# Output-projection residual stored by feature block instead of by token tile, with the first layer norm's transposes, split-weight engine choice and feature-split copy adjusted to match

A Trainium2 kernel in Tile, reviewed for correctness before it was run.

## The reference

~~~python
import math
import jax, jax.numpy as jnp
from jax import lax
import numpy as np
D_MODEL = 1024
BATCH = 1
SEQ = 1024
DEPTH = 1
DEC_BATCH = 8
DEC_SEQ = 1
PAST_LEN = 8192
PAGE_SIZE = 128
N_M_HEADS = 4
M_HEAD_DIM = D_MODEL // N_M_HEADS
M_WIDTH = N_M_HEADS * M_HEAD_DIM
CHUNK = 64
POOL_WINDOWS = (2, 4, 8, 16)
N_POOL_GROUPS = len(POOL_WINDOWS)
POOL_GROUP_DIM = D_MODEL // N_POOL_GROUPS
POOL_WIDTH = N_POOL_GROUPS * POOL_GROUP_DIM
POOL_BUF = max(POOL_WINDOWS) - 1
N_MEM = 256
N_X_HEADS = 4
X_HEAD_DIM = D_MODEL // N_X_HEADS
X_WIDTH = N_X_HEADS * X_HEAD_DIM
D_FF = ((8 * D_MODEL // 3 + 127) // 128) * 128
CONV_WIDTH = 3
N_BRANCH = 3
ALPHA = (2.0 * DEPTH) ** 0.25
BETA = (8.0 * DEPTH) ** -0.25
LN_EPS = 1e-5
NEG = -1e30
IN_SPLITS = (M_WIDTH, M_WIDTH, M_WIDTH, M_WIDTH, N_M_HEADS, N_M_HEADS, POOL_WIDTH, X_WIDTH, N_BRANCH * D_MODEL)
IN_WIDTH = sum(IN_SPLITS)
IN_OFFSETS = tuple(int(v) for v in np.cumsum(IN_SPLITS)[:-1])
F_GATE_OFF = 4 * M_WIDTH + N_M_HEADS
kernel_name = "hybrid_mlstm_pool_memxattn_step"
def layer_norm(x, g, b):
    xf = x.astype(jnp.float32)
    mu = jnp.mean(xf, axis=-1, keepdims=True)
    var = jnp.mean(jnp.square(xf - mu), axis=-1, keepdims=True)
    return ((xf - mu) * lax.rsqrt(var + LN_EPS) * g.astype(jnp.float32) + b.astype(jnp.float32)).astype(x.dtype)
def mlstm_chunkwise(q, k, v, ig, lf, C0, n0, m0):
    B, L, H, Dk = q.shape
    f32 = jnp.float32
    Lc = min(CHUNK, L)
    nc = -(-L // Lc)
    pad = nc * Lc - L
    q = q.astype(f32)
    k = k.astype(f32) * (Dk ** -0.5)
    v = v.astype(f32)
    ig = ig.astype(f32)
    lf = lf.astype(f32)
    if pad:
        p4 = ((0, 0), (0, pad), (0, 0), (0, 0))
        p3 = ((0, 0), (0, pad), (0, 0))
        q, k, v = jnp.pad(q, p4), jnp.pad(k, p4), jnp.pad(v, p4)
        ig = jnp.pad(ig, p3, constant_values=NEG)
        lf = jnp.pad(lf, p3)
    def to_chunks(t):
        return jnp.moveaxis(t.reshape((B, nc, Lc) + t.shape[2:]), 1, 0)
    causal = jnp.tril(jnp.ones((Lc, Lc), dtype=bool))[None, :, :, None]
    def step(carry, inp):
        C, n, m = carry
        qc, kc, vc, ic, fc = inp
        b = jnp.cumsum(fc, axis=1)
        a = ic - b
        mt = b + jnp.maximum(m[:, None, :], lax.cummax(a, axis=1))
        inter = jnp.exp(m[:, None, :] + b - mt)
        logd = a[:, None, :, :] + b[:, :, None, :] - mt[:, :, None, :]
        dmat = jnp.exp(jnp.where(causal, logd, NEG))
        s = jnp.einsum('bthd,bshd->btsh', qc, kc) * dmat
        num = jnp.einsum('btsh,bshd->bthd', s, vc) + inter[..., None] * jnp.einsum('bthd,bhde->bthe', qc, C)
        den = jnp.sum(s, axis=2) + inter * jnp.einsum('bthd,bhd->bth', qc, n)
        h = num / jnp.maximum(jnp.abs(den), jnp.exp(-mt))[..., None]
        mL = mt[:, -1]
        bL = b[:, -1]
        ws = jnp.exp(a + bL[:, None] - mL[:, None])
        decay = jnp.exp(m + bL - mL)
        kw = kc * ws[..., None]
        C_new = decay[..., None, None] * C + jnp.einsum('bshd,bshe->bhde', kw, vc)
        n_new = decay[..., None] * n + jnp.sum(kw, axis=1)
        return (C_new, n_new, mL), h
    (C, n, m), h = lax.scan(step, (C0.astype(f32), n0.astype(f32), m0.astype(f32)),
                            tuple(to_chunks(t) for t in (q, k, v, ig, lf)))
    h = jnp.moveaxis(h, 0, 1).reshape(B, nc * Lc, H, Dk)[:, :L]
    return h, C, n, m
def pool_mix(u, buf, pos0, w_pool, pool_scale):
    B, L, _ = u.shape
    P = POOL_BUF
    ext = jnp.concatenate([buf.astype(u.dtype), u], axis=1)
    extf = ext.astype(jnp.float32)
    cs = jnp.concatenate([jnp.zeros((B, 1, POOL_WIDTH), jnp.float32), jnp.cumsum(extf, axis=1)], axis=1)
    pos = pos0 + jnp.arange(L, dtype=jnp.int32)
    outs = []
    for g, w in enumerate(POOL_WINDOWS):
        lo, hi = g * POOL_GROUP_DIM, (g + 1) * POOL_GROUP_DIM
        wsum = cs[:, P + 1:P + 1 + L, lo:hi] - cs[:, P + 1 - w:P + 1 - w + L, lo:hi]
        cnt = jnp.minimum(w, pos + 1).astype(jnp.float32)[None, :, None]
        outs.append(wsum / cnt - extf[:, P:, lo:hi])
    d = jnp.stack(outs, axis=2).astype(u.dtype)
    y = jnp.einsum('blgc,gce->blge', d, w_pool).reshape(B, L, POOL_WIDTH) * pool_scale
    return y, ext[:, -P:]
def mem_kv(mem, w_kv):
    B = mem.shape[0]
    kv = (mem @ w_kv).reshape(B, N_MEM, 2, N_X_HEADS, X_HEAD_DIM)
    return kv[:, :, 0], kv[:, :, 1]
def mem_xattn(xq, mk, mv, w_x_out):
    B, L, _ = xq.shape
    q = xq.reshape(B, L, N_X_HEADS, X_HEAD_DIM).astype(jnp.float32)
    s = jnp.einsum('blhd,bmhd->bhlm', q, mk.astype(jnp.float32)) * (X_HEAD_DIM ** -0.5)
    p = jax.nn.softmax(s, axis=-1)
    o = jnp.einsum('bhlm,bmhd->blhd', p, mv.astype(jnp.float32)).astype(xq.dtype)
    return o.reshape(B, L, X_WIDTH) @ w_x_out
def conv_ffn(x, buf, w_up, conv_w, conv_b, w_down):
    L = x.shape[1]
    hup = x @ w_up
    ext = jnp.concatenate([buf.astype(hup.dtype), hup], axis=1)
    c = ext[:, 0:L] * conv_w[0] + ext[:, 1:L + 1] * conv_w[1] + ext[:, 2:L + 2] * conv_w[2] + conv_b
    a, b = jnp.split(c, 2, axis=-1)
    return (jax.nn.gelu(a) * b) @ w_down, ext[:, -(CONV_WIDTH - 1):]
def trunk_layer(x, mk, mv, C0, n0, m0, pbuf, cbuf, pos0,
                w_in, b_in, mh_g, w_m_out, w_pool, pool_scale, w_x_out, w_o,
                ln1_g, ln1_b, w_up, conv_w, conv_b, w_down, ln2_g, ln2_b):
    B, L, _ = x.shape
    proj = x @ w_in + b_in
    q, k, v, o, ig, fg, u, xq, gates = jnp.split(proj, IN_OFFSETS, axis=-1)
    hs = lambda t: t.reshape(B, L, N_M_HEADS, M_HEAD_DIM)
    lf = jax.nn.log_sigmoid(fg.astype(jnp.float32))
    ht, C, n, m = mlstm_chunkwise(hs(q), hs(k), hs(v), ig, lf, C0, n0, m0)
    hc = jax.nn.sigmoid(hs(o).astype(jnp.float32)) * ht
    mu = jnp.mean(hc, axis=-1, keepdims=True)
    var = jnp.mean(jnp.square(hc - mu), axis=-1, keepdims=True)
    hn = (hc - mu) * lax.rsqrt(var + LN_EPS) * mh_g.reshape(N_M_HEADS, M_HEAD_DIM).astype(jnp.float32)
    y_m = hn.reshape(B, L, M_WIDTH).astype(x.dtype) @ w_m_out
    y_p, pbuf_new = pool_mix(u, pbuf, pos0, w_pool, pool_scale)
    y_x = mem_xattn(xq, mk, mv, w_x_out)
    g = jax.nn.sigmoid(gates.reshape(B, L, N_BRANCH, D_MODEL))
    mix = (g[:, :, 0] * y_m + g[:, :, 1] * y_p + g[:, :, 2] * y_x) @ w_o
    x = layer_norm(ALPHA * x + mix, ln1_g, ln1_b)
    f, cbuf_new = conv_ffn(x, cbuf, w_up, conv_w, conv_b, w_down)
    x = layer_norm(ALPHA * x + f, ln2_g, ln2_b)
    return (x, C.astype(C0.dtype), n.astype(n0.dtype), m.astype(m0.dtype),
            pbuf_new.astype(pbuf.dtype), cbuf_new.astype(cbuf.dtype))
def setup_inputs(seed: int = 0) -> dict:
    key = jax.random.key(seed)
    ks = iter(jax.random.split(key, 40))
    def nrm(shape, scale):
        return scale * jax.random.normal(next(ks), shape, jnp.float32)
    d = {}
    d['x_prompt'] = nrm((BATCH, SEQ, D_MODEL), 1.0)
    d['mem_prompt'] = nrm((BATCH, N_MEM, D_MODEL), 1.0)
    d['x_sample'] = nrm((DEC_BATCH, DEC_SEQ, D_MODEL), 1.0)
    d['cache_mem_k'] = nrm((DEPTH, DEC_BATCH, N_MEM, N_X_HEADS, X_HEAD_DIM), 1.0)
    d['cache_mem_v'] = nrm((DEPTH, DEC_BATCH, N_MEM, N_X_HEADS, X_HEAD_DIM), 1.0)
    d['state_C'] = nrm((DEPTH, DEC_BATCH, N_M_HEADS, M_HEAD_DIM, M_HEAD_DIM), 1.0)
    d['state_n'] = nrm((DEPTH, DEC_BATCH, N_M_HEADS, M_HEAD_DIM), 1.0)
    d['state_m'] = nrm((DEPTH, DEC_BATCH, N_M_HEADS), 1.0)
    d['state_pool'] = nrm((DEPTH, DEC_BATCH, POOL_BUF, POOL_WIDTH), 1.0)
    d['state_conv'] = nrm((DEPTH, DEC_BATCH, CONV_WIDTH - 1, 2 * D_FF), 1.0)
    d['ln_in_g'] = 1.0 + nrm((D_MODEL,), 0.02)
    d['ln_in_b'] = nrm((D_MODEL,), 0.02)
    d['w_in'] = nrm((DEPTH, D_MODEL, IN_WIDTH), D_MODEL ** -0.5)
    b_in = nrm((DEPTH, IN_WIDTH), 0.02)
    d['b_in'] = b_in.at[:, F_GATE_OFF:F_GATE_OFF + N_M_HEADS].add(jnp.linspace(3.0, 6.0, N_M_HEADS))
    d['mh_g'] = 1.0 + nrm((DEPTH, M_WIDTH), 0.02)
    d['w_m_out'] = nrm((DEPTH, M_WIDTH, D_MODEL), M_WIDTH ** -0.5)
    d['w_pool'] = nrm((DEPTH, N_POOL_GROUPS, POOL_GROUP_DIM, POOL_GROUP_DIM), POOL_GROUP_DIM ** -0.5)
    d['pool_scale'] = 1.0 + nrm((DEPTH, POOL_WIDTH), 0.02)
    d['w_mem_kv'] = nrm((DEPTH, D_MODEL, 2 * X_WIDTH), D_MODEL ** -0.5)
    d['w_x_out'] = nrm((DEPTH, X_WIDTH, D_MODEL), X_WIDTH ** -0.5)
    d['w_o'] = nrm((DEPTH, D_MODEL, D_MODEL), BETA * D_MODEL ** -0.5)
    d['ln1_g'] = 1.0 + nrm((DEPTH, D_MODEL), 0.02)
    d['ln1_b'] = nrm((DEPTH, D_MODEL), 0.02)
    d['w_up'] = nrm((DEPTH, D_MODEL, 2 * D_FF), D_MODEL ** -0.5)
    d['conv_w'] = nrm((DEPTH, CONV_WIDTH, 2 * D_FF), CONV_WIDTH ** -0.5)
    d['conv_b'] = nrm((DEPTH, 2 * D_FF), 0.02)
    d['w_down'] = nrm((DEPTH, D_FF, D_MODEL), BETA * D_FF ** -0.5)
    d['ln2_g'] = 1.0 + nrm((DEPTH, D_MODEL), 0.02)
    d['ln2_b'] = nrm((DEPTH, D_MODEL), 0.02)
    return d
def reference(x_prompt, mem_prompt, x_sample, cache_mem_k, cache_mem_v, state_C, state_n, state_m,
              state_pool, state_conv, ln_in_g, ln_in_b, w_in, b_in, mh_g, w_m_out, w_pool, pool_scale,
              w_mem_kv, w_x_out, w_o, ln1_g, ln1_b, w_up, conv_w, conv_b, w_down, ln2_g, ln2_b):
    dt = x_prompt.dtype
    xp = layer_norm(x_prompt, ln_in_g, ln_in_b)
    xs = layer_norm(x_sample, ln_in_g, ln_in_b)
    pC, pn, pm, ppool, pconv, pmk, pmv = [], [], [], [], [], [], []
    sC, sn, sm, spool, sconv = [], [], [], [], []
    for l in range(DEPTH):
        w = (w_in[l], b_in[l], mh_g[l], w_m_out[l], w_pool[l], pool_scale[l], w_x_out[l], w_o[l],
             ln1_g[l], ln1_b[l], w_up[l], conv_w[l], conv_b[l], w_down[l], ln2_g[l], ln2_b[l])
        mk, mv = mem_kv(mem_prompt, w_mem_kv[l])
        xp, C1, n1, m1, pb1, cb1 = trunk_layer(
            xp, mk, mv,
            jnp.zeros((BATCH, N_M_HEADS, M_HEAD_DIM, M_HEAD_DIM), dt),
            jnp.zeros((BATCH, N_M_HEADS, M_HEAD_DIM), dt),
            jnp.zeros((BATCH, N_M_HEADS), dt),
            jnp.zeros((BATCH, POOL_BUF, POOL_WIDTH), dt),
            jnp.zeros((BATCH, CONV_WIDTH - 1, 2 * D_FF), dt),
            0, *w)
        pC.append(C1); pn.append(n1); pm.append(m1); ppool.append(pb1); pconv.append(cb1)
        pmk.append(mk); pmv.append(mv)
        xs, C2, n2, m2, pb2, cb2 = trunk_layer(
            xs, cache_mem_k[l], cache_mem_v[l], state_C[l], state_n[l], state_m[l],
            state_pool[l], state_conv[l], PAST_LEN, *w)
        sC.append(C2); sn.append(n2); sm.append(m2); spool.append(pb2); sconv.append(cb2)
    return (xp, xs,
            jnp.stack(pC), jnp.stack(pn), jnp.stack(pm), jnp.stack(ppool), jnp.stack(pconv),
            jnp.stack(pmk), jnp.stack(pmv),
            jnp.stack(sC), jnp.stack(sn), jnp.stack(sm), jnp.stack(spool), jnp.stack(sconv))
_first_inputs = setup_inputs
def setup_inputs(seed=0):
    import zlib
    import numpy as np
    out = dict(_first_inputs(seed))
    spreads = {}
    factors = {'cache_mem_k': 2.745,
     'mh_g': 8.0,
     'pool_scale': 8.0,
     'ln1_b': 2.706,
     'conv_b': 6.21,
     'ln2_g': 3.122,
     'ln2_b': 2.739}
    for name, (base, spread) in spreads.items():
        noise = np.random.default_rng([zlib.crc32(name.encode()), seed]).standard_normal(out[name].shape)
        drawn = base * np.exp(spread * noise) if base else spread * noise
        out[name] = __import__('jax').numpy.asarray(drawn.astype(out[name].dtype))
    for name, factor in factors.items():
        out[name] = (out[name] * factor).astype(out[name].dtype)
    return out
_narrow_inputs = setup_inputs
def setup_inputs(seed=0):
    out = dict(_narrow_inputs(seed))
    wider = {'mh_g': 4.34, 'pool_scale': 4.98, 'ln2_g': 3.52, 'ln2_b': 3.51}
    for name, times in wider.items():
        mean = out[name].mean()
        out[name] = (mean + times * (out[name] - mean)).astype(out[name].dtype)
    return out
_drawn_inputs = setup_inputs
def setup_inputs(seed=0):
    import zlib
    import numpy as np
    out = dict(_drawn_inputs(seed))
    spreads = {}
    factors = {}
    for name, (base, spread) in spreads.items():
        noise = np.random.default_rng([zlib.crc32(name.encode()), seed]).standard_normal(out[name].shape)
        drawn = base * np.exp(spread * noise) if base else spread * noise
        out[name] = __import__('jax').numpy.asarray(drawn.astype(out[name].dtype))
    for name, factor in factors.items():
        out[name] = (out[name] * factor).astype(out[name].dtype)
    return out
~~~

## The kernel before

This version passed the check below.

Parts that the change does not touch are left out, as marked.

~~~python
from contextlib import ExitStack
import concourse.bass as bass
import concourse.tile as tile
from concourse import mybir
from concourse.masks import make_identity
from concourse._compat import with_exitstack
F32 = mybir.dt.float32
F32R = mybir.dt.float32r
AF = mybir.ActivationFunctionType
OP = mybir.AluOpType
AX = mybir.AxisListType
D = 1024
T = 1024
NS = 8
TT = T + NS
ALPHA = 2.0 ** 0.25
EPS = 1e-5
FF = 2816
NFF = FF // 128
OFF_G, OFF_U, OFF_XQ, OFF_GATE = 4096, 4104, 5128, 6152
PASSES = (((640, 392), (8, 5, 6, 7)), ((256, 384), (2, 3, 4)), ((0, 256), (0, 1)))
CHUNKS = ((0, 384), (384, 384), (768, 264))
NH = 21
NW = 3
NEG = -1e30
EARLY = 4
PARTS = 2
SHARE = 0.1
AGE = 2.0
GRAIN = 0.6
class Side:
    def __init__(self, lanes):
        self.lanes = [[] for _ in range(lanes)]
        self.credit = [0.0] * lanes
        self.done = set()
    def add(self, lane, name, gen):
        self.lanes[lane].append((name, gen))
    def step(self, i):
# ... lines 39 to 80 left out
def tile_hybrid_step(ctx: ExitStack, tc: tile.TileContext, x_prompt, mem_prompt, x_sample, cache_mem_k,
# ... lines 82 to 88 left out
    cp = ctx.enter_context(tc.tile_pool(name="consts", bufs=1))
    xp = ctx.enter_context(tc.tile_pool(name="xT", bufs=1))
    wp = ctx.enter_context(tc.tile_pool(name="weights", bufs=2))
    hp = ctx.enter_context(tc.tile_pool(name="rows", bufs=NH))
    pp = ctx.enter_context(tc.tile_pool(name="psum", bufs=1, space=bass.MemoryType.PSUM))
    dp = ctx.enter_context(tc.tile_pool(name="scratch", bufs=1, space=bass.MemoryType.DRAM))
    uid = [0]
    def nm(s):
        uid[0] += 1
        return f"{s}_{uid[0]}"
    def H(s, dt=F32):
        return hp.tile([128, TT], dt, tag="h", name=nm(s))
    def PS(s="ps"):
        return pp.tile([128, 512], F32, tag="s", bufs=5, name=nm(s))
    def DR(s, shape):
        return dp.tile(shape, F32, tag=nm(s), name=nm(s))
    def raw_f(t):
        return t.bitcast(F32)
    side = Side(2)
    ident = cp.tile([128, 128], F32, name="ident")
    make_identity(nc, ident)
    cmask = cp.tile([128, 128], F32, name="cmask")
# ... lines 111 to 113 left out
    warm = cp.tile([128, 1], F32, name="warm")
    nc.scalar.activation(warm, ident[:, 0:1], AF.Copy)
    wz = cp.tile([128, 128], mybir.dt.bfloat16, name="wz")
# ... lines 117 to 120 left out
    xhi = xp.tile([128, 8, TT], F32R, name="xhi")
    xlo = xp.tile([128, 8, TT], F32R, name="xlo")
    units = []
    def weight_tile(s, tag, bufs, dt):
        t = wp.tile([128, 1024], dt, tag=tag, bufs=bufs, name=nm(tag)) if s.tile is None else s.tile(dt)
        return t[:, :s.nk * s.w].rearrange("p (k c) -> p k c", k=s.nk)
    def load(s):
        t = H("raw")[:, :1024] if s.early else wp.tile([128, 1024], F32, tag="raw", bufs=2, name=nm("raw"))
        s.raw = t[:, :s.nk * s.w].rearrange("p (k c) -> p k c", k=s.nk)
        nc.sync.dma_start(s.raw, s.src)
    def split_part(s, k):
# ... lines 132 to 135 left out
        ks = slice(k * n, (k + 1) * n)
        nc.scalar.activation(s.hi[:, ks], s.raw[:, ks], AF.Copy)
        (nc.gpsimd if s.pool else nc.vector).tensor_sub(s.lo[:, ks], s.raw[:, ks], raw_f(s.hi[:, ks]))
    def run_units(first_loads):
        order, last_use = [], {}
        for i, u in enumerate(units):
            if isinstance(u.split, Split):
                if u.split not in order:
                    order.append(u.split)
                last_use[u.split] = i
# ... lines 146 to 148 left out
        def load_more(first=0):
            while len(here) < len(order):
                n = len(here)
                s = order[n]
                if n < first or n < min(split + 2, free + NW + 1) or s.early and n < split + EARLY:
                    load(s)
                    here[n] = clock
                else:
                    break
        def tick(us, force=False):
            nonlocal split, part, clock, last
            clock += us
            if split not in here or not (split < free + NW or order[split].tile):
                return
            if not force and (clock - last < space or clock - here[split] < AGE):
                return
            last = clock
# ... lines 166 to 172 left out
        for i, u in enumerate(units):
# ... lines 174 to 180 left out
            tick(0.0)
            if i + 2 < len(units) and units[i + 2].ahead:
                units[i + 2].ahead()
            for c0, n in u.chunks:
                ci = CHUNKS.index((c0, n)) if (c0, n) in CHUNKS else 0
                if u.need:
                    u.need(ci)
                dense += 1
                wide = u.wide and dense % 2
                p = PS("pd") if wide else pp.tile([128, 512], F32, tag="d", bufs=3, name=nm("pd"))
                seq = []
                for k in range(u.nk):
                    xh, xl = u.mov(k, c0, n)
                    wh = u.split.hi[:, k, u.col:u.col + u.m]
                    seq += [(wh, xh), (wh, xl)]
                    if u.split.lo is not None:
                        seq.append((u.split.lo[:, k, u.col:u.col + u.m], xh))
                us = 0.0
                for j, (a, b) in enumerate(seq):
                    nc.tensor.matmul(p[:u.m, :n], lhsT=a, rhs=b, start=j == 0, stop=j == len(seq) - 1)
                    us += u.ratio * max(n, 256) / 2400.0
                    if us >= GRAIN and len(seq) - j > 3:
                        tick(us)
                        side.advance(us)
                        us = 0.0
                post[:] = [g for g in post if next(g, g) is not g]
                g = u.evac(ci, c0, n, p)
                if g:
                    post.append(g)
                tick(us)
                side.advance(us)
            if u.after:
                u.after()
        flush()
    post = []
# ... lines 216 to 227 left out
    def mov_x(k, c0, n):
        return xhi[:, k, c0:c0 + n], xlo[:, k, c0:c0 + n]
    w_in2 = w_in[0]
    rowsA = hp.tile([128, 128], F32, tag="h", name="rowsA")
    rowsB = hp.tile([128, 128], F32, tag="h", name="rowsB")
    rowsC = hp.tile([128, 128], F32, tag="h", name="rowsC")
# ... lines 234 to 239 left out
    def load_x(i):
        xt[i] = H(f"x{i}")
        if i < 8:
            nc.sync.dma_start(xt[i][:, :D], x_prompt[0, i * 128:(i + 1) * 128, :])
        else:
            nc.sync.dma_start(xt[i][:NS, :D], x_sample[:, 0, :])
    def load_rows():
        for dst, src, n in ((0, b_in[0, :4096], 32), (32, b_in[0, OFF_U:], 40), (72, mh_g[0], 8),
# ... lines 248 to 258 left out
    bg = cp.tile([64, 1], F32, name="bg")
    wg = cp.tile([128, 8, 8], F32, name="wg")
    m0 = cp.tile([4, NS], F32, name="m0")
    colA = cp.tile([128, 120], F32, name="colA")
    colB = cp.tile([128, 176], F32, name="colB")
    kbias = cp.tile([128, 8], F32, name="kbias")
# ... lines 265 to 267 left out
    def make_cols():
        p = PS()
        nc.tensor.transpose(p[:, :120], rowsA[:120], ident[:120, :120])
        nc.vector.tensor_copy(colA, p[:, :120])
        nc.vector.tensor_scalar_mul(kbias, colA[:, 8:16], 1.0 / 16.0)
    def make_conv_cols():
        p = PS()
        nc.tensor.transpose(p[:, :88], rowsB[:88], ident[:88, :88])
        nc.tensor.transpose(p[:, 88:176], rowsC[:88], ident[:88, :88])
        nc.vector.tensor_copy(colB, p[:, :176])
    sp = ctx.enter_context(tc.tile_pool(name="small", bufs=4))
    half = cp.tile([128, 1], F32, name="half")
    nc.vector.memset(half, -0.5)
    def ln_stats(parts, n):
        st = sp.tile([128, 2, 6], F32, name=nm("st"), tag="st")
        for i, p in enumerate(parts):
            nc.vector.bn_stats(st[:n, i, :], p)
        return mean_dev(st, len(parts), n)
    def mean_dev(st, parts, n):
        mv = sp.tile([128, 2], F32, name=nm("mv"), tag="mv")
        nc.vector.bn_aggr(mv[:n], st[:n, :parts, :])
        rs = sp.tile([128, 1], F32, name=nm("rs"), tag="rs")
        nc.vector.tensor_scalar_add(rs[:n], mv[:n, 1:2], EPS)
        nc.gpsimd.tensor_tensor(out=rs[:n], in0=rs[:n], in1=half[:n], op=OP.pow)
        return mv, rs
    def normalise(out, src, mv, rs, n):
        nc.vector.tensor_scalar(out, src, mv[:n, 0:1], rs[:n], op0=OP.subtract, op1=OP.mult)
    def minus_mean(mv, rs, n):
        nb = sp.tile([128, 1], F32, name=nm("nb"), tag="nb")
        nc.vector.scalar_tensor_tensor(nb[:n], mv[:n, 0:1], -1.0, rs[:n], op0=OP.mult, op1=OP.mult)
        return nb
    def to_features(rows, c0, n, g0, b0, wait, per=1):
        for f in range(8):
            p = PS()
            for j, (t, m) in enumerate(rows):
                nc.tensor.transpose(p[:, j * 128:j * 128 + m], t[:m, f * 128:(f + 1) * 128], ident[:m, :m])
            tmp = cur[0].tile([128, 392], F32, tag="tmp", bufs=3, name=nm("tmp"))
            nc.scalar.activation(tmp[:, :n], p[:, :n], AF.Identity, bias=colA[:, b0 + f:b0 + f + 1],
                                 scale=colA[:, g0 + f:g0 + f + 1])
            nc.vector.tensor_copy(xhi[:, f, c0:c0 + n], tmp[:, :n])
            nc.vector.tensor_sub(xlo[:, f, c0:c0 + n], tmp[:, :n], raw_f(xhi[:, f, c0:c0 + n]))
            if f % per == per - 1:
                yield wait * per
    def rows_of(t):
        return 128 if t < 8 else NS
    def g_rows_in():
        st = {}
        for i in range(10):
            if i < 9:
                m = rows_of(i)
                st[i] = ln_stats([xt[i][:m, :512], xt[i][:m, 512:D]], m)
            if i:
                m = rows_of(i - 1)
                normalise(xt[i - 1][:m, :D], xt[i - 1][:m, :D], *st[i - 1], m)
                ready.append(i - 1)
            yield 2.8
    def g_ln_in():
        for c, (c0, n) in enumerate(CHUNKS):
            tiles = (3 * c, 3 * c + 1, 3 * c + 2)
            while tiles[-1] not in ready:
                yield 1.0
            yield 2.0
            yield from to_features([(xt.pop(i), rows_of(i)) for i in tiles], c0, n, LIG, LIB, 1.0)
            ready.append(f"in{c}")
    ready = []
    def wait_for(what):
        while what not in ready:
            side.advance(0.5)
    ph = ExitStack()
    cur = [ph.enter_context(tc.tile_pool(name="phase0", bufs=2))]
    def next_phase(name):
        flush()
        ph.close()
        cur[0] = ph.enter_context(tc.tile_pool(name=name, bufs=2))
    def GX(s, bufs=4):
        return cur[0].tile([128, TT], F32, tag="gx", bufs=bufs, name=nm(s))
    def K1(p=128, w=256, dt=F32):
        return cur[0].tile([128, 258], dt, tag="k1", bufs=9, name=nm("k1"))[:p, :w]
    memT = [[H(f"memT{i}{p}", F32R)[:, :1024].rearrange("p (k c) -> p k c", k=4) for i in range(2)]
            for p in "hl"]
    def mem_transposes():
        for k in range(8):
            p = PS()
            for i in range(2):
                nc.tensor.transpose(p[:, i * 128:(i + 1) * 128], memr[i][:, k * 128:(k + 1) * 128], ident)
            a, b = memT[0][k // 4][:, k % 4, :], memT[1][k // 4][:, k % 4, :]
            nc.scalar.activation(a, p[:, :256], AF.Copy)
            nc.vector.tensor_sub(b, p[:, :256], raw_f(a))
    def mov_mem(k, c0, n):
        return memT[0][k // 4][:, k % 4, c0:c0 + n], memT[1][k // 4][:, k % 4, c0:c0 + n]
# ... lines 358 to 360 left out
    def kv_unit(j, split, col):
        f = j % 8
        def evac(ci, c0, n, p):
            if j % 4 == 0:
                kvH[j // 4] = H("kvT")
            t = kvT[j] = kvH[j // 4][:, (j % 4) * 256:(j % 4 + 1) * 256]
            nc.scalar.activation(t, p[:, :256], AF.Copy)
        return Unit(split, col, 8, mov_mem, evac, chunks=((0, 256),))
    def g_kv_rows():
        for w in range(2):
            rows = [H("kvr") for _ in range(2)]
            for f in range(8):
                q = PS()
                t = kvT[8 * w + f]
                for i in range(2):
                    nc.tensor.transpose(q[:, i * 128:(i + 1) * 128], t[:, i * 128:(i + 1) * 128], ident)
                for i in range(2):
                    nc.vector.tensor_copy(rows[i][:, f * 128:(f + 1) * 128], q[:, i * 128:(i + 1) * 128])
                if not w:
                    nc.sync.dma_start(ktD[f // 2][:, f % 2, :], t)
                yield 2.0
# ... lines 382 to 388 left out
    for j, (s, c) in enumerate(weight_pairs(w_mem_kv[0], 0, 2048)):
        u = kv_unit(j, s, c)
        s.pool = j > 1
        s.early = True
        if j == 0:
# ... lines 394 to 398 left out
        if j == 1:
            def second():
                load_x(1)
                load_x(2)
                side.add(0, "rows_in", g_rows_in())
            u.before = second
        if j == 3:
            u.before = lambda: (make_cols(), side.add(1, "ln_in", g_ln_in()))
        if 4 <= j <= 9:
            u.before = lambda i=j - 1: load_x(i)
        if j == 10:
            u.before = load_rest
        if j == 14:
            u.before = lambda: (gate_prepare(), make_conv_cols())
        units.append(u)
    RT = cp.tile([128, 8, 4, 4], F32, name="RT")
    dec = cp.tile([128, 4, 8], F32, name="dec")
    decS = cp.tile([128, 32], F32, name="decS")
    wsS = cp.tile([128, 32], F32, name="wsS")
    scol = cp.tile([32, 3], F32, name="scol")
    sD = DR("sD", [3, 32])
    smpT = cp.tile([128, 4, 2, 32], F32, name="smpT")
# ... lines 421 to 424 left out
    def gate_prepare():
        w = H("gatew", F32R)[:, :800].rearrange("p (k c) -> p k c", k=8)
        GateSplit.hi = w
        nc.vector.memset(raw_f(w), 0.0)
        for i, o in ((0, 0), (4, 32)):
            nc.vector.tensor_copy(w[:, :, o:o + 4], wg[:, :, i:i + 4])
            nc.vector.tensor_sub(w[:, :, 64 + o:68 + o], wg[:, :, i:i + 4], raw_f(w[:, :, o:o + 4]))
        gate_rows["i"], gate_rows["f"] = H("gi"), H("gf")
    def gate_evac(ci, c0, n, p):
# ... lines 434 to 438 left out
        if ci == 2:
            side.add(0, "gates", g_gates())
    def g_gates():
        gi, gf = gate_rows["i"][0:4], gate_rows["f"][0:4]
        e, u, t = H("ge")[0:4], H("gu")[0:4], H("gt")[0:4]
        R = H("R")
# ... lines 445 to 462 left out
        b, mt = u, t
        nc.vector.tensor_tensor_scan(b[:, :T], e[:, :T], lf[:, :T], 0.0, op0=OP.mult, op1=OP.add)
        nc.vector.tensor_tensor_scan(mt[:, :T], lf[:, :T], gi[:, :T], 0.0, op0=OP.add, op1=OP.max)
        yield 6.0
        nc.vector.tensor_copy(b[:, T:], lf[:, T:])
# ... lines 468 to 476 left out
        nc.scalar.activation(R[32:36], mt, AF.Exp, scale=-1.0)
        t3 = lambda z: z[:, :T].rearrange("p (c t) -> p c t", t=128)
        arg = lf
        nc.vector.tensor_add(t3(arg), t3(R[0:4]), t3(bm)[:, :, 127:128].to_broadcast([4, 8, 128]))
# ... lines 481 to 511 left out
    units.append(Unit(GateSplit, 0, 8, mov_x, gate_evac, m=100,
                      need=lambda ci: wait_for(f"in{ci}")))
    units[-1].after = lambda: side.add(1, "kv_rows", g_kv_rows())
    hnD = [DR(f"hnD{p}", [4, 2, 128, TT]) for p in "hl"]
# ... lines 516 to 553 left out
    def g_mlstm(h):
        Q, K, V, O = ([heads[h, w, k] for k in range(2)] for w in "qkvo")
        C1 = cur[0].tile([128, 2, 258], F32, tag="C1", bufs=1, name=nm("C1"))
        CH = H("CH", F32R)
# ... lines 558 to 599 left out
        def B(c):
# ... lines 601 to 625 left out
            r = sp.tile([128, 1], F32, tag="r", name=nm("r"))
# ... lines 627 to 634 left out
        def Cc(c):
# ... lines 636 to 639 left out
            t = [cur[0].tile([128, 2, 128], F32R, tag="hn", bufs=2, name=nm("hh")) for _ in range(2)]
# ... lines 641 to 665 left out
    def g_sample_mlstm():
# ... lines 667 to 683 left out
        s1 = cp.tile([32, 4], F32, name="s1")
# ... lines 685 to 699 left out
        kwT = cp.tile([128, 2, 32], F32, name="kwT")
# ... lines 701 to 776 left out
        sh = cp.tile([128, 2, 2, 32], F32R, name="sh")
# ... lines 778 to 789 left out
    XQ, OT, KV = {}, {}, {}
# ... lines 791 to 802 left out
    def g_xattn(h):
        kv = KV.pop(h)
        KT, VT = ([t[:, x * 512:(x + 1) * 512].rearrange("p (q c) -> p q c", q=2) for x in range(2)]
                  for t in (H("KT", F32R), H("VT", F32R)))
        OT[h] = [[H(f"oT{h}{k}{p}", F32R) for p in "hl"] for k in range(2)]
        P = {}
# ... lines 809 to 822 left out
        def A(i):
# ... lines 824 to 827 left out
            s = sp.tile([128, 2], F32, tag="mx", name=nm("mx"))
# ... lines 829 to 869 left out
    Pm = cp.tile([128, 2, 128], F32R, name="Pm")
    def g_sample_xattn(h):
# ... lines 872 to 891 left out
        sc = sp.tile([128, 2, 8], F32, tag="sc", name=nm("sc"))
# ... lines 893 to 905 left out
        s = sp.tile([128, 2], F32, tag="mx", name=nm("mx"))
# ... lines 907 to 945 left out
        q = sp.tile([128, 2, 16], F32, tag="ot", name=nm("ot"))
# ... lines 947 to 953 left out
    GD = [[DR(f"gD{b}{f}", [128, TT]) for f in range(8)] for b in range(3)]
# ... lines 955 to 957 left out
    def chunk_tile():
        return cur[0].tile([128, 384], F32, tag="ch", bufs=3, name=nm("ch"))
# ... lines 960 to 1000 left out
    def gate_units(b, fs):
        for f, (s, c) in zip(fs, weight_pairs(w_in2, OFF_GATE + 1024 * b + 128 * fs[0], 128 * len(fs))):
            units.append(gate_unit(b, f, s, c, True))
    def on(unit, attr, fn):
        old = getattr(unit, attr)
        setattr(unit, attr, (lambda: (old(), fn())) if old else fn)
    def attend(h):
        load_kv(h)
        side.add(0, f"xa{h}", g_xattn(h))
        side.add(1, f"sxa{h}", g_sample_xattn(h))
    def xo_units(half):
        n0 = len(units)
        for f, (s, c) in enumerate(weight_pairs(w_x_out[0], 0, 1024, k0=4 * half, nk=4)):
            units.append((xo1_unit, xo2_unit)[half](f, s, c))
        on(units[n0], "before", lambda: side.finish(*[f"{w}{h}" for w in ("xa", "sxa") for h in range(2 * half + 2)]))
    n0 = len(units)
    xq_units(0)
    on(units[n0], "before", lambda: (nc.gpsimd.memset(raw_f(Pm), 0.0), side.add(1, "smlstm", g_sample_mlstm())))
    on(units[-1], "after", lambda: attend(0))
    gate_units(0, [0, 1, 2, 3, 4, 5])
    xq_units(1)
    on(units[-1], "after", lambda: attend(1))
    gate_units(0, [6, 7])
    gate_units(2, [0, 1])
    xq_units(2)
    on(units[-1], "after", lambda: attend(2))
    gate_units(2, [2, 3, 4, 5])
    xq_units(3)
    xo_units(0)
    on(units[-6], "after", lambda: attend(3))
    gate_units(2, [6, 7])
    gate_units(1, [0, 1])
    xo_units(1)
    HN = {}
    def load_hn(k):
        HN[k] = [H(f"hn{k}{p}", F32R) for p in "hl"]
        for i in range(2):
            nc.sync.dma_start(raw_f(HN[k][i]), hnD[i][k // 2, k % 2])
    def mov_hn(k, c0, n):
        return HN[k][0][:, c0:c0 + n], HN[k][1][:, c0:c0 + n]
    def mo_unit(f, split, col):
# ... lines 1042 to 1045 left out
        def evac(ci, c0, n, p):
# ... lines 1047 to 1050 left out
            if ci == 2:
                nc.sync.dma_start(mixD[1][f], MX.pop(f))
                GT.pop((0, f))
        return Unit(split, col, 8, mov_hn, evac, ahead=ahead, before=lambda: open_gate(0, f))
    for i, k in ((8, 0), (6, 1), (4, 2), (2, 3)):
        on(units[-i], "after", lambda k=k: load_hn(k))
    gate_units(1, [2, 3])
    on(units[-2], "before", lambda: (load_hn(4), load_hn(5)))
    on(units[-1], "before", lambda: (load_hn(6), load_hn(7)))
    for f, (s, c) in enumerate(weight_pairs(w_m_out[0], 0, 1024)):
        units.append(mo_unit(f, s, c))
    sel = cp.tile([120, 4, 8], F32, name="sel")
    inv = cp.tile([128, 16], F32, name="inv")
    pws = cp.tile([128, 8, 8], F32, name="pws")
# ... lines 1065 to 1086 left out
    DT = {}
    MH_, ML_ = {}, {}
    def u_unit(f, split, col):
# ... lines 1090 to 1100 left out
        def pooled(u):
# ... lines 1102 to 1111 left out
            q = PS()
            nc.tensor.transpose(q[0:23, :128], u[:, T - 15:], ident)
            o = cur[0].tile([23, 128], F32, tag="pt", bufs=2, name=nm("pt"))
            nc.vector.tensor_copy(o, q[0:23, :128])
# ... lines 1116 to 1124 left out
            DT[f] = [H(f"d{f}{p}", F32R) for p in "hl"]
            nc.scalar.activation(DT[f][0], d, AF.Copy)
            nc.vector.tensor_sub(DT[f][1], d, raw_f(DT[f][0]))
        return Unit(split, col, 8, mov_x, evac)
    def mov_d(g):
# ... lines 1130 to 1133 left out
    def po_unit(f, split, col):
        def ahead():
# ... lines 1136 to 1139 left out
            nc.sync.dma_start(MX[f], mixD[1][f])
        order = CHUNKS[::-1] if f > 5 else CHUNKS
        def evac(ci, c0, n, p):
            if f not in MH_:
                MH_[f], ML_[f] = H(f"mh{f}", F32R), H(f"ml{f}", F32R)
            cs = slice(c0, c0 + n)
            g, y = GT[1, f][:, cs], MX[f][:, cs]
            nc.vector.scalar_tensor_tensor(g, p[:, :n], colA[:, PSC + f:PSC + f + 1], g, op0=OP.mult, op1=OP.mult)
            return mixed(y, g, cs, order[2][0] == c0)
        def mixed(y, g, cs, last):
            (nc.vector if f == 7 else nc.gpsimd).tensor_add(y, y, g)
            yield
            nc.scalar.activation(MH_[f][:, cs], y, AF.Copy)
            nc.vector.tensor_sub(ML_[f][:, cs], y, raw_f(MH_[f][:, cs]))
            if last:
                GT.pop((1, f))
                MX.pop(f)
        return Unit(split, col, 2, mov_d(f // 2), evac, chunks=order, ahead=ahead,
                    before=(lambda: open_gate(1, f)) if f < 4 else None)
    g1 = weight_pairs(w_in2, OFF_GATE + 1024, 1024)
    uw = weight_pairs(w_in2, OFF_U, 1024)
    on(units[-2], "before", pool_consts)
    def po(f):
        units.append(po_unit(f, *pw[f]))
    pw = [x for g in range(4) for x in weight_pairs(w_pool[0, g], 0, 256, nk=2)]
    def us(*fs):
        for f in fs:
            units.append(u_unit(f, *uw[f]))
    n0 = len(units)
    us(0, 1, 2, 3)
    on(units[n0], "before", lambda: (next_phase("phase_pool"), pool_sums()))
    for f in (0, 2):
        po(f)
        po(f + 1)
        us(4 + f, 5 + f)
    for f in (4, 6):
        for i in (f, f + 1):
            units.append(gate_unit(1, i, *g1[i], False))
        po(f)
        po(f + 1)
    for u in units[n0:]:
        u.wide = True
    Z = {}
    def mov_mix(k, c0, n):
        return MH_[k][:, c0:c0 + n], ML_[k][:, c0:c0 + n]
    def wo_unit(chunk, tiles, f, split, col):
        def evac(ci, c0, n, p):
            if tiles[-1] not in Z:
                for t in tiles:
                    Z[t] = H(f"z{t}")[:, :1024].rearrange("p (f t) -> p f t", f=8) if t < 8 else \
                        cur[0].tile([128, 8, NS], F32, tag="zs", bufs=1, name="zs")
            tmp = cur[0].tile([128, 392], F32, tag="tmp", bufs=3, name=nm("ztmp"))
            nc.vector.scalar_tensor_tensor(tmp[:, :n], raw_f(xhi[:, f, c0:c0 + n]), ALPHA, p[:, :n], op0=OP.mult,
                                           op1=OP.add)
            for t in tiles:
                a, m = t * 128, rows_of(t)
                nc.vector.scalar_tensor_tensor(Z[t][:, f, :], raw_f(xlo[:, f, a:a + m]), ALPHA,
                                               tmp[:, a - c0:a - c0 + m], op0=OP.mult, op1=OP.add)
        return Unit(split, col, 8, mov_mix, evac, chunks=(chunk,))
    XN = {}
    def g_rows1(tiles):
        st = {}
        for i in range(len(tiles) + 1):
            if i < len(tiles):
                t, m = tiles[i], rows_of(tiles[i])
                p = [PS(), PS()]
                for f in range(8):
                    nc.tensor.transpose(p[f // 4][:m, (f % 4) * 128:(f % 4 + 1) * 128], Z[t][:, f, :], ident)
                st[t] = p, *ln_stats([q[:m] for q in p], m)
                Z.pop(t)
            if i:
                t, m = tiles[i - 1], rows_of(tiles[i - 1])
                p, mv, rs = st.pop(t)
                XN[t] = cur[0].tile([128, D], F32, tag="xn", bufs=3, name=nm("xn"))
                nb = minus_mean(mv, rs, m)
                for h in range(2):
                    nc.scalar.activation(XN[t][:m, h * 512:(h + 1) * 512], p[h][:m], AF.Identity, bias=nb[:m],
                                         scale=rs[:m])
            if i == 3 and tiles[0] == 8:
                few_to_features(XN.pop(8))
            yield 2.6
    def few_to_features(rows):
        p = PS()
        for f in range(8):
            nc.tensor.transpose(p[:, f * NS:(f + 1) * NS], rows[:NS, f * 128:(f + 1) * 128], ident[:NS, :NS])
        tmp = cur[0].tile([128, 8, NS], F32, tag="zs", bufs=1, name="xs")
        for f in range(8):
            nc.scalar.activation(tmp[:, f], p[:, f * NS:(f + 1) * NS], AF.Identity,
                                 bias=colA[:, L1B + f:L1B + f + 1], scale=colA[:, L1G + f:L1G + f + 1])
        nc.vector.tensor_copy(xhi[:, :, T:], tmp)
        nc.vector.tensor_sub(xlo[:, :, T:], tmp, raw_f(xhi[:, :, T:]))
    def g_ln1(tiles):
        while tiles[-1] not in XN:
            yield 1.0
        yield 2.0
        tiles = [t for t in tiles if t < 8]
        yield from to_features([(XN[t], 128) for t in tiles], tiles[0] * 128, len(tiles) * 128, L1G, L1B, 1.5)
        ready.append(f"ln1{tiles[-1]}")
    wo = {}
    for i, (chunk, tiles) in enumerate(PASSES):
        pairs = list(enumerate(weight_pairs(w_o[0], 0, 1024)))[::-1 if i % 2 else 1]
        for j, (f, sc) in enumerate(pairs):
            if i == 0 or j >= NW:
                wo[f] = sc
                sc[0].pool = i+j>1 and (i < 2 or j % 3)
            units.append(wo_unit(chunk, tiles, f, *wo[f]))
            if i == 0 and j == 0:
                on(units[-1], "before", lambda: next_phase("phase2"))
        on(units[-1], "after", lambda t=tiles, i=i: (side.add(0, f"rows1{i}", g_rows1(t)),
                                                             side.add(1, f"ln1{i}", g_ln1(t))))
    on(units[-1], "after", lambda: side.add(0, "sconv", g_state_conv()))
    CA, GH, RW = {}, {}, {}
    Z2 = {}
    STT = {}
    TL = {}
    def g_state_conv():
        stT = STT[0] = H("stT")[:, :704].rearrange("p (f j b) -> p f j b", f=44, j=2)
        rows = []
        for q in range(6):
            n = 8 if q < 5 else 4
            t = H("sconv")
            for j in range(2):
                nc.sync.dma_start(t[j * 8:(j + 1) * 8, :n * 128], state_conv[0, :, j, q * 1024:q * 1024 + n * 128])
            rows.append((n, t))
        yield 5.0
        for q, (n, t) in enumerate(rows):
            p = PS()
            for i in range(n):
                nc.tensor.transpose(p[:, i * 16:(i + 1) * 16], t[:16, i * 128:(i + 1) * 128], ident[:16, :16])
            nc.vector.tensor_copy(stT[:, q * 8:q * 8 + n].rearrange("p f j b -> p (f j b)"), p[:, :n * 16])
            yield 1.0
        nc.sync.dma_start(s_conv[0, :, 0], state_conv[0, :, 1])
    def up_unit(ft, split, col):
        isb = ft >= NFF
        j = ft % NFF
        box = {}
        def evac(ci, c0, n, p):
            if not box:
                box["n"] = 0
                box["r"] = cur[0].tile([128, TT], F32, tag="hup", bufs=2, name=nm("hup")) if ft > 1 else H("hup")
                box["c"] = H(f"cv{ft}")
                if j % 2 == 0 and not isb:
                    TL[j // 2] = sp.tile([128, 4, 10], F32, tag="tl", bufs=2, name=nm("tl"))
            rw, cc = box["r"], box["c"]
            nc.scalar.activation(rw[:, c0:c0 + n], p[:, :n], AF.Copy)
            nc.scalar.activation(cc[:, c0:c0 + n], p[:, :n], AF.Identity, bias=colB[:, 132 + ft:133 + ft],
                                 scale=colB[:, 88 + ft:89 + ft])
            box["n"] += 1
            if box["n"] == 3:
                return convolved(rw, cc)
        def convolved(rw, cc):
# ... lines 1291 to 1293 left out
            for a, b in ((cc[:, 1:T], (rw[:, :T - 1], w1)), (cc[:, 2:T], (rw[:, :T - 2], w0)),
                         (cc[:, T:], (STT[0][:, ft, 1, :], w1)), (cc[:, T:], (STT[0][:, ft, 0, :], w0))):
                nc.vector.scalar_tensor_tensor(a, b[0], b[1], a, op0=OP.mult, op1=OP.add)
            yield
            if not isb:
                nc.scalar.activation(cc, cc, AF.Gelu_apprx_tanh)
                CA[j] = cc
                return
            nc.gpsimd.tensor_mul(cc, CA.pop(j), cc)
            if j % 2:
                q = PS()
                for i in range(4):
                    nc.tensor.transpose(q[0:10, i * 128:(i + 1) * 128], tl[:, i, :], ident)
                o = cur[0].tile([10, 512], F32, tag="ot", bufs=2, name=nm("ot"))
                nc.vector.tensor_copy(o, q[0:10, :])
                for half in range(2):
                    a = half * FF + (j - 1) * 128
                    nc.sync.dma_start(p_conv[0, 0, :, a:a + 256], o[0:2, half * 256:(half + 1) * 256])
                    nc.sync.dma_start(s_conv[0, :, 1, a:a + 256], o[2:10, half * 256:(half + 1) * 256])
            for _ in range(1 if j < NFF - 1 else 3):
                yield
            GH[j] = [H(f"g{j}{p}", F32R) for p in "hl"]
            nc.scalar.activation(GH[j][0], cc, AF.Copy)
            nc.vector.tensor_sub(GH[j][1], cc, raw_f(GH[j][0]))
        return Unit(split, col, 8, mov_x, evac)
    def mov_g(j0):
# ... lines 1320 to 1322 left out
        return mov
    def down_unit(j0, nk, f, split, col, chunks=CHUNKS, after=None):
        def evac(ci, c0, n, p):
            cs = slice(c0, c0 + n)
            if j0 == 0:
                if ci == 0:
                    Z2[f] = H(f"z2{f}")
                nc.vector.scalar_tensor_tensor(Z2[f][:, cs], raw_f(xhi[:, f, cs]), ALPHA, p[:, :n], op0=OP.mult,
                                               op1=OP.add)
                nc.vector.scalar_tensor_tensor(Z2[f][:, cs], raw_f(xlo[:, f, cs]), ALPHA, Z2[f][:, cs], op0=OP.mult,
                                               op1=OP.add)
            else:
                nc.vector.tensor_add(Z2[f][:, cs], p[:, :n], Z2[f][:, cs])
            if f == 7 and chunks is CHUNKS and ci == 2:
                for k in range(nk):
                    GH.pop(j0 + k)
        return Unit(split, col, nk, mov_g(j0), evac, chunks=chunks, after=after)
    def up_half(p, isb):
        c0 = (FF if isb else 0) + p * 256
        for i, (s, c) in enumerate(weight_pairs(w_up[0], c0, 256)):
            units.append(up_unit((NFF if isb else 0) + 2 * p + i, s, c))
    def down(j0, nk):
        for f, (s, c) in enumerate(weight_pairs(w_down[0], 0, 1024, k0=j0, nk=nk)):
# ... lines 1346 to 1349 left out
    for i in range(2):
        u = units[n0 + i]
        units.append(Unit(u.split, u.col, 8, mov_x, u.evac, chunks=CHUNKS[:1]))
        u.chunks = CHUNKS[:0:-1]
        u.need = lambda ci: [wait_for(f"ln1{t}") for t in need[:0:-1][:3 - ci]]
    def open_phase3():
        wait_for("ln11")
        next_phase("phase3")
        side.finish("sconv")
    units[n0 + 2].before = open_phase3
    n1 = len(units)
# ... lines 1361 to 1379 left out
    LP = {}
    def ln2_half(t, h):
        m = rows_of(t)
        if h == 0:
            LP[t] = [PS(), PS()], sp.tile([128, 2, 6], F32, name=nm("st"), tag="st")
        p, st = LP[t][0][h], LP[t][1]
        for f in range(4):
            nc.tensor.transpose(p[:m, f * 128:(f + 1) * 128], Z2[4 * h + f][:, t * 128:t * 128 + m], ident)
        nc.vector.bn_stats(st[:m, h, :], p[:m])
    def ln2_dev(t):
        m = rows_of(t)
        p, st = LP[t]
        mv, rs = mean_dev(st, 2, m)
        LP[t] = p, mv, rs, minus_mean(mv, rs, m)
    def ln2_out(t, slow):
        m = rows_of(t)
        p, mv, rs, nb = LP.pop(t)
        y = H("y")
        dst = y_prompt[0, t * 128:(t + 1) * 128] if t < 8 else y_sample[:, 0]
        yh = [y[:m, :512], y[:m, 512:D]]
        g, b = ([gb[x][:m, :512], gb[x][:m, 512:D]] for x in range(2))
        nc.scalar.activation(yh[1], p[1][:m], AF.Identity, bias=nb[:m], scale=rs[:m])
        nc.vector.scalar_tensor_tensor(yh[0], p[0][:m], mv[:m, 0:1], g[0], op0=OP.subtract, op1=OP.mult)
        nc.vector.scalar_tensor_tensor(yh[0], yh[0], rs[:m], b[0], op0=OP.mult, op1=OP.add)
        nc.sync.dma_start(dst[:, :512], yh[0])
        e = nc.gpsimd if slow else nc.vector
        e.tensor_mul(yh[1], yh[1], g[1])
        e.tensor_add(yh[1], yh[1], b[1])
# ... lines 1408 to 1419 left out
    last[-1][0].tile = lambda dt: cur[0].tile([128, TT], dt, tag="hup", bufs=2, name=nm("wl"))
    for i, (chunk, tiles) in enumerate(PASSES):
        for f, (s, c) in enumerate(last):
            units.append(down_unit(18, 4, f, s, c, chunks=(chunk,)))
            if i == 0 and f == 0:
                on(units[-1], "before", load_gb)
        if i < 2:
            on(units[-1], "after", lambda i=i, tiles=tiles: side.add(0, f"ln2{i}", g_ln2(tiles)))
        else:
            on(units[-3], "after", lambda: [ln2_half(t, 0) for t in tiles])
    for u in units[n1:]:
# ... lines 1431 to 1439 left out
_INS = ['x_prompt', 'mem_prompt', 'x_sample', 'cache_mem_k', 'cache_mem_v', 'state_C', 'state_n', 'state_m',
        'state_pool', 'state_conv', 'ln_in_g', 'ln_in_b', 'w_in', 'b_in', 'mh_g', 'w_m_out', 'w_pool', 'pool_scale',
        'w_mem_kv', 'w_x_out', 'w_o', 'ln1_g', 'ln1_b', 'w_up', 'conv_w', 'conv_b', 'w_down', 'ln2_g', 'ln2_b']
_OUTS = [(1, 1024, 1024), (8, 1, 1024), (1, 1, 4, 256, 256), (1, 1, 4, 256), (1, 1, 4), (1, 1, 15, 1024),
         (1, 1, 2, 5632), (1, 1, 256, 4, 256), (1, 1, 256, 4, 256), (1, 8, 4, 256, 256), (1, 8, 4, 256), (1, 8, 4),
         (1, 8, 15, 1024), (1, 8, 2, 5632)]
def kernel(**inputs):
# ... lines 1447 to 1452 left out
    for name in _INS:
        a = _np.ascontiguousarray(inputs[name])
        arrays[f"in_{name}_dram"] = a
        args.append(nc.dram_tensor(f"in_{name}_dram", a.shape, mybir.dt.from_np(a.dtype), kind="ExternalInput").ap())
    for i, shape in enumerate(_OUTS):
        args.append(nc.dram_tensor(f"out_{i}_dram", shape, F32, kind="ExternalOutput").ap())
# ... lines 1459 to 1463 left out
~~~

## The change

The residual sum after `w_o` is now kept feature-major: each unit writes its whole chunk of `n` tokens into one slice of a shared row tile, so two vector operations replace one wide operation and one per token tile. `g_rows1` then transposes token columns straight out of those slices. The high half of the normalised features moves from the vector engine to the scalar engine, to take load off the vector engine, and the `w_o` splits return to their default engine for the low half.

~~~diff
--- before.py
+++ after.py
@@ -303,9 +303,9 @@
                 nc.tensor.transpose(p[:, j * 128:j * 128 + m], t[:m, f * 128:(f + 1) * 128], ident[:m, :m])
             tmp = cur[0].tile([128, 392], F32, tag="tmp", bufs=3, name=nm("tmp"))
             nc.scalar.activation(tmp[:, :n], p[:, :n], AF.Identity, bias=colA[:, b0 + f:b0 + f + 1],
                                  scale=colA[:, g0 + f:g0 + f + 1])
-            nc.vector.tensor_copy(xhi[:, f, c0:c0 + n], tmp[:, :n])
+            nc.scalar.activation(xhi[:, f, c0:c0 + n], tmp[:, :n], AF.Copy)
             nc.vector.tensor_sub(xlo[:, f, c0:c0 + n], tmp[:, :n], raw_f(xhi[:, f, c0:c0 + n]))
             if f % per == per - 1:
                 yield wait * per
     def rows_of(t):
@@ -1178,36 +1178,34 @@
         po(f)
         po(f + 1)
     for u in units[n0:]:
         u.wide = True
-    Z = {}
+    Z, ZT = {}, {}
     def mov_mix(k, c0, n):
         return MH_[k][:, c0:c0 + n], ML_[k][:, c0:c0 + n]
     def wo_unit(chunk, tiles, f, split, col):
         def evac(ci, c0, n, p):
-            if tiles[-1] not in Z:
-                for t in tiles:
-                    Z[t] = H(f"z{t}")[:, :1024].rearrange("p (f t) -> p f t", f=8) if t < 8 else \
-                        cur[0].tile([128, 8, NS], F32, tag="zs", bufs=1, name="zs")
-            tmp = cur[0].tile([128, 392], F32, tag="tmp", bufs=3, name=nm("ztmp"))
-            nc.vector.scalar_tensor_tensor(tmp[:, :n], raw_f(xhi[:, f, c0:c0 + n]), ALPHA, p[:, :n], op0=OP.mult,
-                                           op1=OP.add)
-            for t in tiles:
-                a, m = t * 128, rows_of(t)
-                nc.vector.scalar_tensor_tensor(Z[t][:, f, :], raw_f(xlo[:, f, a:a + m]), ALPHA,
-                                               tmp[:, a - c0:a - c0 + m], op0=OP.mult, op1=OP.add)
+            per = 1024 // n
+            if (c0, f // per) not in ZT:
+                ZT[c0, f // per] = H(f"z{f}")
+            z = Z[c0, f] = ZT[c0, f // per][:, f % per * n:(f % per + 1) * n]
+            nc.vector.scalar_tensor_tensor(z, raw_f(xhi[:, f, c0:c0 + n]), ALPHA, p[:, :n], op0=OP.mult, op1=OP.add)
+            nc.vector.scalar_tensor_tensor(z, raw_f(xlo[:, f, c0:c0 + n]), ALPHA, z, op0=OP.mult, op1=OP.add)
         return Unit(split, col, 8, mov_mix, evac, chunks=(chunk,))
     XN = {}
-    def g_rows1(tiles):
+    def g_rows1(c0, tiles):
         st = {}
         for i in range(len(tiles) + 1):
             if i < len(tiles):
                 t, m = tiles[i], rows_of(tiles[i])
                 p = [PS(), PS()]
                 for f in range(8):
-                    nc.tensor.transpose(p[f // 4][:m, (f % 4) * 128:(f % 4 + 1) * 128], Z[t][:, f, :], ident)
+                    nc.tensor.transpose(p[f // 4][:m, (f % 4) * 128:(f % 4 + 1) * 128], Z[c0, f][:, t * 128 - c0:t * 128 - c0 + m], ident)
                 st[t] = p, *ln_stats([q[:m] for q in p], m)
-                Z.pop(t)
+                if t == tiles[-1]:
+                    for d in (Z, ZT):
+                        for key in [x for x in d if x[0] == c0]:
+                            d.pop(key)
             if i:
                 t, m = tiles[i - 1], rows_of(tiles[i - 1])
                 p, mv, rs = st.pop(t)
                 XN[t] = cur[0].tile([128, D], F32, tag="xn", bufs=3, name=nm("xn"))
@@ -1240,13 +1238,12 @@
         pairs = list(enumerate(weight_pairs(w_o[0], 0, 1024)))[::-1 if i % 2 else 1]
         for j, (f, sc) in enumerate(pairs):
             if i == 0 or j >= NW:
                 wo[f] = sc
-                sc[0].pool = i+j>1 and (i < 2 or j % 3)
             units.append(wo_unit(chunk, tiles, f, *wo[f]))
             if i == 0 and j == 0:
                 on(units[-1], "before", lambda: next_phase("phase2"))
-        on(units[-1], "after", lambda t=tiles, i=i: (side.add(0, f"rows1{i}", g_rows1(t)),
+        on(units[-1], "after", lambda t=tiles, i=i, c0=chunk[0]: (side.add(0, f"rows1{i}", g_rows1(c0, t)),
                                                              side.add(1, f"ln1{i}", g_ln1(t))))
     on(units[-1], "after", lambda: side.add(0, "sconv", g_state_conv()))
     CA, GH, RW = {}, {}, {}
     Z2 = {}
~~~

## The check

The check is the build for the chip, then a run in the instruction-level simulator with its race detector on. The run must end, and the outputs must be finite and agree with the reference within bounds. The ways it can end:

A. it passes
B. a data race: two accesses to the same memory (SBUF, PSUM or DRAM) that nothing orders, a PSUM bank conflict among them
C. a semaphore race: a wait that different increments can meet, or an increment or clear that is not ordered with a wait and can change what the wait sees
D. deadlock or hang: instructions wait on each other for ever, whether the build finds the cycle, the simulator stops, or the run times out
E. NaN or inf turns up in an output or on the way
F. wrong values: finite, but they differ from the reference by more than the check allows
G. a read of memory that was never written or still holds another tile's data, or an access out of bounds
H. the build refuses the kernel: no space, an operand or instruction that the hardware rules do not allow, or a check of the builder such as low-precision accumulation
I. the chip stops the program with an error

## The review, before the run

**Row-tile slots (tag "h", `NH = 21`).** This is the place that deserves the least trust, because the number and lifetime of the Z tiles change.
- `MH_` and `ML_` hold 16 slots through all three passes, which leaves 5.
- Pass 0 has n=392 and `per = 1024 // n` = 2, so it takes 4 tiles. It took 3 plus the small "zs" tile before. Total 20.
- Pass 1 has n=384 and takes 4 tiles, where it took 3. Pass 2 has n=256, `per` = 4, and takes 2 as before.
- Pass 1's first tile takes slot 21. Its second is first written at the third unit's evacuation, since f runs 7, 6, 5 and `f // per` changes at 5.
- A pass 1 unit has 24 matmuls of 384/2400 = 0.16 µs, or 3.84 µs, taking `u.ratio` as 1. The third evacuation therefore comes about 11.5 µs in.
- `g_rows1` for pass 0 yields 2.6 per step, so the last token tile is transposed about 7.8 µs in. All four pass 0 tiles have had their last reader by then.
- Pass 2's second tile comes at its fifth unit, about 12.8 µs in. Pass 1's last transposes come about 5.2 µs in.
- `Side.advance` is not shown. Those transposes need only PSUM tag "s", "xn" and the small tiles. None of these waits for a new Z tile as long as the side work is traced before the write that waits, and `wo` units are not `wide`, so their accumulators use tag "d". No cycle closes in that order.
- The older layout was tighter at the start of pass 1: it wanted 22 slots at the first evacuation.

**Indices.**
- `f % per * n` parses as `(f % per) * n`. The highest ends are 784, 768 and 1024, all within TT = 1032.
- The transposes read `t * 128 - c0`. With c0=640, tile 8 gives 384:392 and tiles 5 to 7 give 0:384. With c0=256 and c0=0 the tiles also start at column 0.
- Every column read was written by one of the eight evacuations. The reader is added in the last unit's `after`, and this `evac` is not a deferred generator.

**Dictionaries.** Z keys are `(c0, f)` and ZT keys are `(c0, f // per)`, with c0 distinct per pass. Entries are popped only at `t == tiles[-1]`, after that tile's transposes, so no later step needs them. The lambda binds `c0=chunk[0]` as a default, so late binding does not bite.

**In-place sum.** The second `scalar_tensor_tensor` reads and writes the same `z` range elementwise. `Z2` already uses this form. The order of additions matches the old code: ALPHA·hi + p, then + ALPHA·lo.

**xhi hazards.** Pass 0's layer norm writes columns 640 to 1031, while pass 1's evacuation reads 256 to 639. Each range is read by its own evacuation before it is overwritten, and Tile orders the accesses.

**Copy on the scalar engine.** `nc.scalar.activation(xhi[...], tmp[:, :n], AF.Copy)` writes an F32R tile, as `MH_`, `GH` and the weight splits already do. The low half subtracts the stored high half, so a different rounding is compensated. The "tmp" tile with 3 buffers still flows forward through scalar, scalar and vector.

**PSUM.** Transposes still write four 128-column blocks into each of two tiles. `bn_stats` reads only `q[:m]`, which is fully written. The matmul groups are unchanged. Nothing new reads PSUM from GpSimd, which the Trainium skill's "PSUM — Partial Sum Buffer" forbids.

**Pool tiles.** "zs" now serves only `few_to_features`, and "tmp" only `to_features`. Phase space does not grow.

**Removed `pool` line.** Other splits, such as those in `gate_units`, are used without a visible assignment, so a default must exist. Either engine computes the same SBUF subtraction, so only speed changes.

Chances: A 91%, B 1%, C 0.5%, D 3.5%, E 0.5%, F 1.5%, G 0.5%, H 1%, I 0.5%.

Forecast: A.

## The result

The version passed the check. It also gave the right result on a Trainium2 chip.

## An earlier try

An earlier version of this change deadlocked:

~~~text
DeadlockException: Deadlock detected!
Tile raw_2497_15400 (needed by I-15401, InstDMACopy from kernel.py::130) is waiting for a slot of tag 'raw' of pool 'weights' (bufs=2); all of that tag's slots are held by raw_2464_15182, raw_2486_15342.
Tile z5_2468_15215 (needed by I-15216, InstTensorScalarPtr from kernel.py::1190) is waiting for a slot of tag 'h' of pool 'rows' (bufs=21); all of that tag's slots are held by mh0_2295_13880, mh1_2302_13922, mh2_2340_14188, mh3_2347_14230, mh4_2401_14677, mh5_2406_14712, mh6_2430_14933, mh7_2435_14968, ml0_2296_13881, ml1_2303_13923, ml2_2341_14189, ml3_2348_14231, ml4_2402_14678, ml5_2407_14713, ml6_2431_14934, ml7_2436_14969, z0_2443_15035, z1_2448_15071, z2_2453_15107, z3_2458_15143, z4_2463_15179.
Tile pd_2473_15274 (needed by I-15275, InstMatmult from kernel.py::200) is waiting for a slot of tag 'd' of pool 'psum' (bufs=3); all of that tag's slots are held by pd_2467_15188, pd_2469_15218, pd_2471_15246.
If the tiles on a line above must be live at the same time, raise bufs= for their tag or give some of them another tag.
  line 1453, in kernel: with _tile.TileContext(nc) as tc:
~~~

From that version to this one:

~~~diff
--- before.py
+++ after.py
@@ -1173,41 +1173,44 @@
         po(f + 1)
         us(4 + f, 5 + f)
     for f in (4, 6):
         for i in (f, f + 1):
             units.append(gate_unit(1, i, *g1[i], False))
         po(f)
         po(f + 1)
     for u in units[n0:]:
         u.wide = True
-    Z = {}
+    Z, ZT = {}, {}
     def mov_mix(k, c0, n):
         return MH_[k][:, c0:c0 + n], ML_[k][:, c0:c0 + n]
     def wo_unit(chunk, tiles, f, split, col):
         def evac(ci, c0, n, p):
-            if f not in Z:
-                Z[f] = H(f"z{f}")
-            z = Z[f][:, c0:c0 + n]
+            per = 1024 // n
+            if (c0, f // per) not in ZT:
+                ZT[c0, f // per] = H(f"z{f}")
+            z = Z[c0, f] = ZT[c0, f // per][:, f % per * n:(f % per + 1) * n]
             nc.vector.scalar_tensor_tensor(z, raw_f(xhi[:, f, c0:c0 + n]), ALPHA, p[:, :n], op0=OP.mult, op1=OP.add)
             nc.vector.scalar_tensor_tensor(z, raw_f(xlo[:, f, c0:c0 + n]), ALPHA, z, op0=OP.mult, op1=OP.add)
         return Unit(split, col, 8, mov_mix, evac, chunks=(chunk,))
     XN = {}
-    def g_rows1(tiles):
+    def g_rows1(c0, tiles):
         st = {}
         for i in range(len(tiles) + 1):
             if i < len(tiles):
                 t, m = tiles[i], rows_of(tiles[i])
                 p = [PS(), PS()]
                 for f in range(8):
-                    nc.tensor.transpose(p[f // 4][:m, (f % 4) * 128:(f % 4 + 1) * 128], Z[f][:, t * 128:t * 128 + m], ident)
+                    nc.tensor.transpose(p[f // 4][:m, (f % 4) * 128:(f % 4 + 1) * 128], Z[c0, f][:, t * 128 - c0:t * 128 - c0 + m], ident)
                 st[t] = p, *ln_stats([q[:m] for q in p], m)
-                if t == 1:
-                    Z.clear()
+                if t == tiles[-1]:
+                    for d in (Z, ZT):
+                        for key in [x for x in d if x[0] == c0]:
+                            d.pop(key)
             if i:
                 t, m = tiles[i - 1], rows_of(tiles[i - 1])
                 p, mv, rs = st.pop(t)
                 XN[t] = cur[0].tile([128, D], F32, tag="xn", bufs=3, name=nm("xn"))
                 nb = minus_mean(mv, rs, m)
                 for h in range(2):
                     nc.scalar.activation(XN[t][:m, h * 512:(h + 1) * 512], p[h][:m], AF.Identity, bias=nb[:m],
                                          scale=rs[:m])
             if i == 3 and tiles[0] == 8:
@@ -1233,19 +1236,19 @@
     wo = {}
     for i, (chunk, tiles) in enumerate(PASSES):
         pairs = list(enumerate(weight_pairs(w_o[0], 0, 1024)))[::-1 if i % 2 else 1]
         for j, (f, sc) in enumerate(pairs):
             if i == 0 or j >= NW:
                 wo[f] = sc
             units.append(wo_unit(chunk, tiles, f, *wo[f]))
             if i == 0 and j == 0:
                 on(units[-1], "before", lambda: next_phase("phase2"))
-        on(units[-1], "after", lambda t=tiles, i=i: (side.add(0, f"rows1{i}", g_rows1(t)),
+        on(units[-1], "after", lambda t=tiles, i=i, c0=chunk[0]: (side.add(0, f"rows1{i}", g_rows1(c0, t)),
                                                              side.add(1, f"ln1{i}", g_ln1(t))))
     on(units[-1], "after", lambda: side.add(0, "sconv", g_state_conv()))
     CA, GH, RW = {}, {}, {}
     Z2 = {}
     STT = {}
     TL = {}
     def g_state_conv():
         stT = STT[0] = H("stT")[:, :704].rearrange("p (f j b) -> p f j b", f=44, j=2)
         rows = []
~~~

## Which parts matter

Each of these was run through the same check:

- the change without its part at lines 307 to 307 (from `nc.vector.tensor_copy(xhi[:, f, c0:c0 + n], tmp[:, :n])`) of the kernel before: passed the check

## Why

**Slots of tag "h".** The pool has `NH = 21` slots, and `MH_` and `ML_` hold 16 of them through all three passes. The earlier try's message agrees, for the point where it stopped: it lists eight `mh`, eight `ml` and `z0` to `z4` as holders, 21 in all. Five slots are left for the residual.

**Why the earlier try could not work.** It kept one tile per feature for all three passes (`if f not in Z:`), so it wanted 16 + 8 = 24 slots.
- In code order, `z0` to `z4` come first, and `z5` is first written after them.
- The last readers of `z0` to `z4` are the transposes of the last pass, later still. The later passes also write `z0` to `z4`, from accumulators of tag "d" (3 buffers) that wait behind `z5`'s evacuation.
- So `z5` waits for a slot that frees only after work that needs `z5`. No reordering helps.
- The wait for `pd_2473` fits as a consequence. `pd_2467` is numbered just before `z5_2468`, so its evacuation appears to be the blocked write. How the `raw` wait joins in is not settled by the message.

**Why this version works.** The tile is keyed by pass: `if (c0, f // per) not in ZT:`.
- Pass 0 (n=392, `per` 2) takes 4 tiles, 20 slots in total.
- Pass 1 (n=384, `per` 2, f from 7 down) takes slot 21 for f=7 and 6. At f=5, f=3 and f=1 it needs one release of a pass 0 tile each.
- Pass 2 (n=256, `per` 4) takes slot 21, once pass 0's last tile is released, and needs one release of a pass 1 tile at f=4.

Each release waits for transposes of an earlier pass. Those read tiles of their own pass, already written, and need PSUM tag "s", "xn" and small tiles. None of them needs the waiting tile, and they are traced before the write that waits, so no cycle closes.

The kernel before also depended on such a release. It held 16 + 3 and asked for 3 more at pass 1's first evacuation, which makes 22, and it passed.

**Slips that would have broken it.** None of these was run.
- Dropping `c0` from both keys would let a later pass find and write an earlier pass's tile while the entry is still there, and would stretch that tile's life again.
- Popping before `t == tiles[-1]` would leave later token tiles without their entries, a Python error while the kernel is traced.
- Leaving out `- c0` in `Z[c0, f][:, t * 128 - c0:t * 128 - c0 + m]` would address wrong columns wherever c0 is not 0. For t=8 it would start at 1024 in a slice 392 wide.

**Columns.** The slices end at 784, 768 and 1024, inside `TT` = 1032. Tile 8 reads columns 384 to 391 of its slice, which the evacuation wrote.

**Sum in place.** Both `scalar_tensor_tensor` calls keep the old order: ALPHA·hi + p, then + ALPHA·lo. Only the storage moved, and `Z2` already used the in-place form.

**Copy on the scalar engine.** `xlo` is formed from `raw_f(xhi[...])`, the value actually stored, so a difference in rounding goes into the low half. The change without this part also passed, so the check passes with either engine.

**What stays open.** Most of the code of `Side` and the default of `pool` are left out above. The `pool` line was already gone in the earlier try, and no run isolates it. The passes show that the default works, not how it is set. How close the slot waits come to stalling is not measured.

## On a chip

A right result on a Trainium2 chip is reported, so the simulator pass is not the only evidence here. A simulator pass alone would leave open the chip's rounding of the F32R copy, on which nothing is shown; how often and from what starting state the chip was run is not stated.

## The review in hindsight

The forecast was right, and the deciding step was the slot count per pass: 16 held, 4 tiles in pass 0, slot 21 at the start of pass 1. With it went the remark that the transposes which free the old tiles need none of the new ones: "None of these waits for a new Z tile". The earlier try failed at exactly this resource, so "the place that deserves the least trust" was well chosen. The comparison with the kernel before, 22 slots wanted at the first evacuation of pass 1, was a strong second support.

There is one real weakness. The microsecond estimates (11.5 against 7.8, 12.8 against 5.2) assume `u.ratio` is 1 and a steady `Side.advance`. They bear on the order of tracing and on stalls, and under `tc.manual_schedule()` a slot deadlock turns on that order as well as on dependences. The review did give the dependence argument afterwards, but that argument holds only with the transposes traced before the write that waits, so the verdict rested in part on the times.

A smaller point: "zs" and "tmp" were said to have a single user each, which the printed lines support but the left-out lines could contradict.

## What to carry to other kernels

When a change gives a buffer a new shape, recount the slots of its tag by lifetime: how many tiles are held, and which later instruction is the last to access each. For each wait for a slot, check whether the releasing instructions need the waiting tile, directly or through another slot held behind it; if they do, the wait never ends. Here a dictionary key that includes the pass let a tile's life end with that pass's transposes; a key by feature alone stretched eight tiles over three passes and deadlocked the build.
